# A change to a kernel

A Trainium2 kernel in raw Bass. Each change is traced through the code before it is run; then its result is given, and at the end why.

## The inputs

From the reference program:

~~~python
D_MODEL = 1024
BATCH = 1
SEQ = 256
DEPTH = 4
N_MIXERS = 3
N_MLA = (DEPTH + 2) // 3
N_MOBA = (DEPTH + 1) // 3
N_SSD = DEPTH // 3
NORM_EPS = 1e-6
NEG_INF = -1e30
MAX_POS_OFFSET = 4096
MLA_HEADS = 16
MLA_Q_RANK = 256
MLA_KV_RANK = 256
MLA_NOPE = 128
MLA_ROPE = 64
MLA_V = 128
ROPE_BASE = 10000.0
ATTN_QBLOCK = 128
MOBA_HEADS = 8
MOBA_HEAD_DIM = D_MODEL // MOBA_HEADS
MOBA_BLOCK = 256
MOBA_TOPK = 3
MOBA_QCHUNK = 16
REL_BUCKETS = 32
REL_MAX_DIST = 128
SSD_INNER = 2 * D_MODEL
SSD_HEAD_DIM = 64
SSD_HEADS = SSD_INNER // SSD_HEAD_DIM
SSD_GROUPS = 2
SSD_HEADS_PER_GROUP = SSD_HEADS // SSD_GROUPS
SSD_STATE = 128
SSD_CONV = 4
SSD_CONV_DIM = SSD_INNER + 2 * SSD_GROUPS * SSD_STATE
SSD_IN_DIM = SSD_INNER + SSD_CONV_DIM + SSD_HEADS
SSD_CHUNK = 128
MLP_HIDDEN = 4 * D_MODEL
kernel_name = 'hybrid_mla_moba_ssd_trunk'
~~~

The reference program's inputs, by name, type and shape:

~~~text
x: float32 [1, 256, 1024]
positions: int32 [1, 256]
norm_mix: float32 [4, 1024]
norm_mlp: float32 [4, 1024]
norm_final: float32 [1024]
rel_bias: float32 [32, 8]
mla_w_in: float32 [2, 1024, 576]
mla_q_norm: float32 [2, 256]
mla_w_uq: float32 [2, 256, 3072]
mla_kv_norm: float32 [2, 256]
mla_w_ukv: float32 [2, 256, 4096]
mla_w_o: float32 [2, 2048, 1024]
moba_w_qkv: float32 [1, 1024, 3072]
moba_w_o: float32 [1, 1024, 1024]
ssd_w_in: float32 [1, 1024, 4640]
ssd_conv_w: float32 [1, 4, 2560]
ssd_conv_b: float32 [1, 2560]
ssd_dt_bias: float32 [1, 32]
ssd_a_log: float32 [1, 32]
ssd_d: float32 [1, 32]
ssd_norm: float32 [1, 2048]
ssd_w_out: float32 [1, 2048, 1024]
mlp_w1: float32 [4, 1024, 4096]
mlp_w2: float32 [4, 4096, 1024]
~~~

## The kernel

This version passes the check below. Parts that the changes do not touch are left out, as marked.

~~~python
import math
from contextlib import ExitStack
import numpy as np
import concourse.bass as bass
from concourse import mybir
F32 = mybir.dt.float32
F32R = mybir.dt.float32r
I32 = mybir.dt.int32
ALU = mybir.AluOpType
ACT = mybir.ActivationFunctionType
AX = mybir.AxisListType
P = 128
SEQ = 256
T = SEQ // P
DM = 1024
KD = DM // P
DEPTH = 4
EPS = 1e-6
NEG = -1e30
HID = 4 * DM
CH = 256
NCH = HID // CH
# ... lines 23 to 28 stand in the diff
MOBA_H, MOBA_D = 8, 128
MOBA_SCALE = MOBA_D ** -0.5
BUCKETS, MAX_DIST = 32, 128
# ... lines 32 to 34 left out
ZT = SSD_IN // P
# ... lines 36 to 40 left out
def shape_constants():
# ... lines 42 to 51 left out
        half = BUCKETS // 2
# ... lines 53 to 55 left out
    upper = (i[None, :] >= i[:, None]).astype(np.float32)
    return {"c_ident": np.eye(P, dtype=np.float32), "c_mask": mask, "c_invfreq": inv.astype(np.float32)[None, :],
            "c_onehot": onehot, "c_upper": upper}
class Jobs:
    def __init__(self, bank_ready, bank_free):
        self.bank_ready, self.bank_free = bank_ready, bank_free
        self.at = {}
# ... lines 63 to 65 left out
    def add(self, key, bank=None, ready=None, freed=None):
        b = (self.last + 1) % 4 if bank is None else bank
        self.last = b
        if ready is None:
            self.n_ready[b] += 1
            ready = (self.bank_ready[b], self.n_ready[b])
        if freed is None:
            self.n_free[b] += 1
            freed = (self.bank_free[b], self.n_free[b])
        assert key not in self.at, key
        self.at[key] = (b, ready, freed, self.prev_freed[b])
        self.prev_freed[b] = freed
def build(nc, A, out, stages):
    ctx = ExitStack()
    with ctx:
        def sb(name, shape, dt=F32, c=ctx):
            return c.enter_context(nc.sbuf_tensor(name, shape, dt))
        def sem(name):
            return ctx.enter_context(nc.semaphore(name))
        kinds = [s[0] for s in stages]
        NN = len(stages) + 1
        raw = sb("raw", [P, SLOTS, UNIT])
        whi = sb("whi", [P, SLOTS, UNIT], F32R)
        wlo = sb("wlo", [P, SLOTS, UNIT], F32R)
        x = sb("x", [P, T, DM])
        xn = sb("xn", [P, T, DM])
        gbc = sb("gbc", [P, DM])
        hhi = sb("hhi", [P, KD, SEQ], F32R)
        hlo = sb("hlo", [P, KD, SEQ], F32R)
# ... lines 95 to 102 stand in the diff
        bank = [ctx.enter_context(nc.psum_tensor(f"bank{b}", [P, 512], F32)) for b in range(4)]
        raw_loaded = [sem(f"raw_loaded{s}") for s in range(SLOTS)]
        w_hi_done = [sem(f"w_hi_done{s}") for s in range(SLOTS)]
        w_split = [sem(f"w_split{s}") for s in range(SLOTS)]
        w_used = [sem(f"w_used{s}") for s in range(SLOTS)]
        bank_ready = [sem(f"bank_ready{b}") for b in range(4)]
        bank_free = [sem(f"bank_free{b}") for b in range(4)]
        ident_loaded = sem("ident_loaded")
        mask_loaded = sem("mask_loaded")
        x_loaded = [sem(f"x_loaded{t}") for t in range(T)]
        x_ready = sem("x_ready")
        gain_loaded = sem("gain_loaded")
        ssq_done = sem("ssq_done")
        ms_done = sem("ms_done")
        rstd_done = sem("rstd_done")
        xn_done = sem("xn_done")
        pool_const = sem("pool_const")
        h_hi_done = sem("h_hi_done")
        acc_done = sem("acc_done")
        relu_done = sem("relu_done")
        usq_done = sem("usq_done")
# ... lines 124 to 129 stand in the diff
        c_ssq = sb("c_ssq", [P, 2, T, 2])
        c_ms = sb("c_ms", [P, 2, T, 2])
        c_rstd = sb("c_rstd", [P, 2, T, 2])
# ... lines 133 to 135 left out
        rinv = sb("rinv", [P, 2, 2])
        crows = sb("crows", [P, P])
        drow = sb("drow", [ZT, 2])
# ... lines 139 to 144 stand in the diff
        g_ms = sb("g_ms", [P, SSD_G, T])
        g_rstd = sb("g_rstd", [P, SSD_G, T])
        kp = sb("kp", [P, T, 4, ROPE])
# ... lines 148 to 181 left out
        with ExitStack() as stage:
            xsT = sb("xsT", [P, ZT, SEQ], F32, stage)
            BT = sb("BT", [P, SSD_G, SEQ], F32, stage)
            CT = sb("CT", [P, SSD_G, SEQ], F32, stage)
# ... lines 186 to 198 left out
        if "ssd" in kinds:
            (ssd_loaded, upper_loaded, acs_stored, dt_abs, dt_exp, dt_u, dt_ln, dt_out, da_done, acs_done, dec_io,
             drows_done, conv_done, silu_done, dec_diff, dec_exp, dec_ready, dx_done, g_done, gsq_done, gadd_done,
             ghi_done, glo_done, gms_done, grstd_done, ssd_half, tokv_done) = (sem(n) for n in (
# ... lines 203 to 205 left out
            dec_loaded = [sem(f"dec_loaded{b}") for b in range(4)]
        at_sems = {L: {n: sem(f"{n}_{L}") for n in ("scores_masked", "exp_done", "probs_normed", "o_hi_done")}
                   for kind, L, i in stages if kind in ("mla", "moba")}
        mla_sems = {L: {n: sem(f"{n}_{L}") for n in
                        ("c_ssq_done", "c_ms_done", "c_rstd_done", "cn_done", "c_hi_done", "kp_done", "q_roped")}
                    for kind, L, i in stages if kind == "mla"}
        rope_loaded = sem("rope_loaded")
        qkvg_loaded = sem("qkvg_loaded")
        ang_done = sem("ang_done")
        sin_done = sem("sin_done")
        bias_dram = nc.dram_tensor("bias_rows", (MOBA_H, P, 384), F32, kind="Internal").ap()
        rel_loaded = sem("rel_loaded")
        brow_stored = sem("brow_stored")
        bias_loaded = sem("bias_loaded")
        units, first = [], {}
# ... lines 221 to 227 left out
        def used(key):
            return w_used[first[key] % SLOTS], first[key] // SLOTS + 1
        jobs = Jobs(bank_ready, bank_free)
# ... lines 231 to 257 left out
        def plan_mla_piece(L, i, g, q):
# ... lines 259 to 271 left out
            if q == 3:
                jobs.add(("v", L, g, 0))
                jobs.add(("v", L, g, 1), ready=used(("ukv", L, g)))
        def plan_mla(j, L, i):
            w_in = A["mla_w_in"][i]
            M = mla_sems[L]
            unit(("cq", L), KD, QR, cols(w_in, 0, QR))
# ... lines 279 to 286 stand in the diff
            if bias_in_mla and j == 0:
                jobs.add("bias")
            for q in range(4):
                plan_mla_piece(L, i, 0, q)
            plan_attn(L, MLA_H, lambda h: plan_mla_piece(L, i, h // 4 + 1, h % 4) if h < MLA_H - MLA_GRP else None,
                      A["mla_w_o"][i])
# ... lines 293 to 342 left out
        for j, (kind, L, i) in enumerate(stages):
# ... lines 344 to 351 left out
            if kind == "ssd":
                plan_ssd(L)
        last_units = {}
        for j, (kind, L, i) in enumerate(stages):
            last_units[j] = {"mla": ("wo", L, MLA_H // 2 - 1), "moba": ("wo", L, MOBA_H // 2 - 1),
# ... lines 357 to 363 stand in the diff
            s = first[key] % SLOTS
            return (whi[:, s, :a * b].rearrange("p (a b) -> p a b", a=a),
                    wlo[:, s, :a * b].rearrange("p (a b) -> p a b", a=a))
        def wait_unit(te, key):
            te.wait_ge(w_split[first[key] % SLOTS], first[key] // SLOTS + 1)
        def open_job(te, key):
            b, _, _, before = jobs.at[key]
            if before:
                te.wait_ge(*before)
            return bank[b]
        def job_ready(eng, key):
            eng.wait_ge(*jobs.at[key][1])
            return bank[jobs.at[key][0]]
        def ready(key):
# ... lines 378 to 380 left out
        def job_copied(eng, key):
            eng.wait_ge(*jobs.at[key][2])
        split_to = {"act": 0, "dve": 0}
        def act_splits(act, key, ahead=AHEAD):
            while split_to["act"] < min(first.get(key, key) + ahead + 1, len(units)):
                n = split_to["act"]
                s, k = n % SLOTS, n // SLOTS
                e = units[n][0] * units[n][1]
                act.wait_ge(raw_loaded[s], raw_count[n])
                if k:
                    act.wait_ge(w_used[s], k)
                nc.scalar.activation(whi[:, s, :e], raw[:, s, :e], ACT.Copy).then_inc(w_hi_done[s], 1)
                split_to["act"] += 1
        def dve_splits(dve, key, ahead=AHEAD):
            while split_to["dve"] < min(first.get(key, key) + ahead + 1, len(units)):
                n = split_to["dve"]
                s, k = n % SLOTS, n // SLOTS
                e = units[n][0] * units[n][1]
                dve.wait_ge(w_hi_done[s], k + 1)
                nc.vector.tensor_tensor(wlo[:, s, :e], raw[:, s, :e], whi[:, s, :e].bitcast(F32),
                                        ALU.subtract).then_inc(w_split[s], 1)
                split_to["dve"] += 1
        dve_count = [0]
        def link(dve, ins):
            dve_count[0] += 1
            ins.then_inc(dve_seq, 1)
            dve.wait_ge(dve_seq, dve_count[0])
        def pair(hi, lo, *index):
            return hi[index], lo[index]
        def mm3(ps, lhs, rhs, start, stop):
            nc.tensor.matmul(ps, lhs[0], rhs[0], start=start, stop=False)
            nc.tensor.matmul(ps, lhs[0], rhs[1], start=False, stop=False)
            return nc.tensor.matmul(ps, lhs[1], rhs[0], start=False, stop=stop)
        def tok(t):
            return slice(t * P, (t + 1) * P)
        def x_value(j, t):
            return (j - 1) * 2 * T + 2 * (t + 1)
        def wait_x(eng, j, t):
            if j == 0:
                eng.wait_ge(x_loaded[t], 16)
            else:
                eng.wait_ge(x_ready, x_value(j, t))
        def act_sumsq(act, j, t):
            wait_x(act, j, t)
            if j * T + t:
                act.wait_ge(ssq_done, j * T + t)
            nc.scalar.activation(junk[:], x[:, t, :], ACT.Square,
                                 accum_out=ssq[:, j * T + t:j * T + t + 1]).then_inc(ssq_done, 1)
        def act_tr(act, j, t):
            for half in range(2):
# ... lines 431 to 444 stand in the diff
        def dve_scale_half(dve, j, t, half):
            n = slice(512 * half, 512 * half + 512)
            if j:
                dve.wait_ge(x_ready, (j - 1) * 2 * T + 2 * t + half + 1)
            else:
                dve.wait_ge(x_loaded[t], 16)
# ... lines 451 to 470 stand in the diff
                nc.vector.tensor_tensor(hlo[:, 4 * half:4 * half + 4, tok(t)],
                                        bank[jobs.at["tr", j, t, half][0]][:].rearrange("p (k n) -> p k n", k=4),
# ... lines 473 to 487 stand in the diff
                dve_residual(dve, j - 1, 1, [1])
                dve_tr(dve, j, 1, [0])
                dve_scale_half(dve, j, 1, 1)
                dve_tr(dve, j, 1, [1])
            else:
                dve_residual(dve, j - 1, 1)
                if j < len(stages):
                    dve_tr(dve, j, 0)
                dve_scale_x(dve, j, 1)
                if j < len(stages):
                    dve_tr(dve, j, 1)
        def dve_square_rstd(dve, j):
            dve.wait_ge(ssq_done, (j + 1) * T)
# ... lines 501 to 506 stand in the diff
                pool.wait_ge(ms_done, norm_index[j] * T + t + 1)
                nc.gpsimd.tensor_tensor(rstd[:, c:c + 1], ms[:, c:c + 1], neghalf[:, 0:1], ALU.pow).then_inc(rstd_done, 1)
        def deferred(j):
            return j < len(stages) and stages[j][0] == "mlp"
        def pe_tr(te, j, t, halves=(0, 1)):
            for half in halves:
                te.wait_ge(xn_done, 2 * (j * T + t) + half + 1)
                ps = open_job(te, ("tr", j, t, half))
                for k in range(4):
                    kk = 4 * half + k
                    mm = nc.tensor.transpose(ps[:, k * P:(k + 1) * P], xn[:, t, kk * P:(kk + 1) * P], ident[:])
                mm.then_inc(ready(("tr", j, t, half)), 1)
        def tile_ready(te, j, t, halves=(0, 1)):
# ... lines 520 to 530 stand in the diff
            w = hi_lo(key)
            for m, ks in parts or [(m, range(KD)) for m in range((width + P - 1) // P)]:
                c = slice(m * P, min((m + 1) * P, width))
                for k in ks:
                    mm = mm3(ps[0:c.stop - c.start, m * SEQ:(m + 1) * SEQ],
                             (w[0][:, k, c], w[1][:, k, c]), (hhi[:, k, :], hlo[:, k, :]), k == 0, k == KD - 1)
            if (m + 1) * P >= width and KD - 1 in ks:
                mm.then_inc(used(key)[0], 1)
# ... lines 539 to 557 left out
        def pe_out(te, key, lhs, first_unit, last_unit, tiles=range(T)):
            wait_unit(te, key)
            wh, wl = hi_lo(key)
            for t in tiles:
# ... lines 562 to 575 left out
                if t == T - 1:
                    mm.then_inc(used(key)[0], 1)
# ... lines 578 to 585 left out
        def dve_residual(dve, j, t, halves=(0, 1)):
            for half in halves:
                if 2 * t + half < 3:
                    dve.wait_ge(acc_done, acc_rounds[j] + 1 + t)
                else:
                    dve.wait_ge(*used(last_units[j]))
                n = slice(512 * half, 512 * half + 512)
                if stages[j][0] == "ssd":
                    ins = nc.vector.scalar_tensor_tensor(out=x[:, t, n], in0=acc[t][half][:],
                                                         scalar=g_rstd[:, 1, t:t + 1], in1=x[:, t, n],
                                                         op0=ALU.mult, op1=ALU.add)
                elif stages[j][0] == "mlp":
                    ins = nc.vector.scalar_tensor_tensor(out=x[:, t, n], in0=acc[t][half][:],
                                                         scalar=rstd[:, j * T + t:j * T + t + 1], in1=x[:, t, n],
                                                         op0=ALU.mult, op1=ALU.add)
                else:
                    ins = nc.vector.tensor_tensor(x[:, t, n], acc[t][half][:], x[:, t, n], ALU.add)
                ins.then_inc(x_ready, 1)
        norm_index, n_full = {}, 0
# ... lines 605 to 609 left out
        for j, (kind, L, i) in enumerate(stages):
# ... lines 611 to 659 left out
        for kind, L, i in stages:
# ... lines 661 to 663 left out
        def pe_attn(te, j, L, heads, qk, qk_waits, v_of, v_waits, piece):
            R = at_sems[L]
# ... lines 666 to 671 left out
            for h in range(heads + 2):
                if h < heads:
# ... lines 674 to 676 left out
                    for t in range(T):
                        dst = ps[:, 0:P] if t == 0 else ps[:, P:3 * P]
# ... lines 679 to 707 left out
        def act_attn(act, L, heads, piece, ahead):
            R = at_sems[L]
            for h in range(heads + 3):
# ... lines 711 to 714 left out
                if h < heads:
                    s = h % 2
                    act.wait_ge(R["scores_masked"], h + 1)
                    nc.scalar.activation(P_sb[:, s, 0:P], S_sb[:, s, 0:P], ACT.Exp, bias=nmx[:, s, 0:1],
                                         accum_out=rsum[:, s, 0:1])
                    nc.scalar.activation(P_sb[:, s, P:3 * P], S_sb[:, s, P:3 * P], ACT.Exp, bias=nmx[:, s, 1:2],
                                         accum_out=rsum[:, s, 1:2]).then_inc(R["exp_done"], 1)
# ... lines 722 to 730 left out
        def dve_attn(dve, L, heads, scale, mask_of, piece, ahead):
            R = at_sems[L]
# ... lines 733 to 758 left out
        def pe_mla_piece(te, L, g, q):
            s = g % 2
            HW, KW = NOPE + ROPE, NOPE + VD
            if q == 0:
# ... lines 763 to 765 left out
                for t in range(T):
                    dst = ps[:, t * 256:(t + 1) * 256].rearrange("p (h d) -> p h d", h=MLA_GRP)
# ... lines 768 to 770 left out
                mm.then_inc(ready(("qpe", L, g)), 1)
            if q == 1:
                wh, wl = hi_lo(("uq", L, g))
                for pr in range(2):
# ... lines 775 to 780 left out
                    mm.then_inc(ready(("qn", L, g, pr)), 1)
            if q == 2:
# ... lines 783 to 788 left out
                mm.then_inc(ready(("qpT", L, g)), 1)
                wait_unit(te, ("ukv", L, g))
                wh, wl = hi_lo(("ukv", L, g))
                for pr in range(2):
# ... lines 793 to 798 left out
                    mm.then_inc(ready(("kn", L, g, pr)), 1)
            if q == 3:
                wh, wl = (w.rearrange("p k (h d) -> p k h d", h=MLA_GRP) for w in hi_lo(("ukv", L, g)))
                for t in range(T):
                    ps = open_job(te, ("v", L, g, t))
                    dst = ps[:].rearrange("p (h d) -> p h d", h=MLA_GRP)
# ... lines 805 to 807 left out
                    mm.then_inc(ready(("v", L, g, t)), 1)
        def act_mla_piece(act, L, g, q):
# ... lines 810 to 812 left out
            if q == 1:
                for pr in range(2):
                    ps = job_ready(act, ("qn", L, g, pr))
                    nc.scalar.activation(qT[:, s, 2 * pr:2 * pr + 2, :], ps[:].rearrange("p (h n) -> p h n", h=2),
                                         ACT.Copy).then_inc(freed(("qn", L, g, pr)), 1)
            if q == 2 and g == 0:
                act_splits(act, ("ukv", L, g))
            if q == 3:
                for t in range(T):
                    ps = job_ready(act, ("v", L, g, t))
                    nc.scalar.activation(v_sb[:, s, t, :], ps[:], ACT.Copy).then_inc(freed(("v", L, g, t)), 1)
        def dve_rope(dve, t, heads, src, src_freed, dst, done, dup):
# ... lines 825 to 838 left out
            nc.vector.tensor_tensor(dst, a, b, ALU.add).then_inc(done, 1)
# ... lines 840 to 856 left out
                    nc.vector.tensor_copy(kT[:, s, 2 * pr:2 * pr + 2, :],
                                          ps[:].rearrange("p (h n) -> p h n", h=2)).then_inc(freed(("kn", L, g, pr)), 1)
        def pe_mla(te, j, L):
# ... lines 860 to 885 stand in the diff
                for b in range(4):
                    mm = nc.tensor.transpose(ps[:, b * P:(b + 1) * P], cn[:, t, b * P:(b + 1) * P], ident[:])
                mm.then_inc(ready(("ct", L, t)), 1)
            te.wait_ge(M["kp_done"], T)
            ps = open_job(te, ("kpT", L))
# ... lines 891 to 895 left out
            mm.then_inc(ready(("kpT", L)), 1)
# ... lines 897 to 910 left out
                    lambda h: [("v", L, h // 4, 0), ("v", L, h // 4, 1)] if h % 4 == 0 else [],
                    lambda te, h: pe_mla_piece(te, L, h // 4 + 1, h % 4) if h < MLA_H - MLA_GRP else None)
        def act_mla(act, j, L, i):
# ... lines 914 to 919 stand in the diff
                    if t or n:
# ... lines 921 to 927 stand in the diff
                                     ACT.Copy).then_inc(M["c_hi_done"], 1)
            ps = job_ready(act, ("kpT", L))
            nc.scalar.activation(kpT[:].rearrange("p a n -> p (a n)"), ps[:], ACT.Copy).then_inc(freed(("kpT", L)), 1)
            for q in range(4):
                act_mla_piece(act, L, 0, q)
            act_attn(act, L, MLA_H, lambda act, h: act_mla_piece(act, L, h // 4 + 1, h % 4)
                     if h < MLA_H - MLA_GRP else None, lambda h: 2)
        def dve_mla(dve, j, L, i):
# ... lines 936 to 941 stand in the diff
                                        ALU.add).then_inc(M["c_ms_done"], 1)
            dve.wait_ge(qkvg_loaded, 64)
            for t in range(T):
                dve.wait_ge(M["c_rstd_done"], t + 1)
                for n in range(2):
                    c = slice(256 * n, 256 * (n + 1))
                    nc.vector.scalar_tensor_tensor(out=cn[:, t, c], in0=bank[jobs.at["c", L, t][0]][:, c],
                                                   scalar=c_rstd[:, i, t, n:n + 1], in1=qkvg[:, i, c], op0=ALU.mult,
                                                   op1=ALU.mult).then_inc(M["cn_done"], 1)
# ... lines 951 to 955 left out
            for t in range(T):
                dve.wait_ge(M["c_hi_done"], t + 1)
                nc.vector.tensor_tensor(clo[:, :, tok(t)], bank[jobs.at["ct", L, t][0]][:].rearrange("p (b n) -> p b n", b=4),
                                        chi[:, :, tok(t)].bitcast(F32), ALU.subtract).then_inc(freed(("ct", L, t)), 1)
# ... lines 960 to 968 left out
        def pool_mla(pool, L, i):
            M = mla_sems[L]
            for t in range(T):
# ... lines 972 to 984 stand in the diff
                mm.then_inc(used(key)[0], 1)
        def pe_moba_piece(te, L, h):
            if h >= 4 and h % 2 == 0:
                for t in range(T):
                    pe_moba_v(te, L, h, t)
# ... lines 990 to 992 left out
        def act_moba_piece(act, L, h):
            for p in {0: (0, 1), 4: (2,), 6: (3,)}.get(h, ()):
                key = ("mv", L, p)
                if p == 0:
                    act_splits(act, key)
                ps = job_ready(act, key)
                nc.scalar.activation(v_sb[:, p % 2, :, 0:256], ps[:].rearrange("p (t n) -> p t n", t=T),
                                     ACT.Copy).then_inc(freed(key), 1)
            key = ("mqk", L, h)
            ps = job_ready(act, key)
# ... lines 1003 to 1009 stand in the diff
                    lambda h, t: v_sb[:, (h // 2) % 2, t, (h % 2) * P:(h % 2 + 1) * P],
                    lambda h: [("mv", L, h // 2)],
# ... lines 1012 to 1023 left out
        def pe_bias(te):
# ... lines 1025 to 1027 left out
            nc.tensor.matmul(ps[0:MOBA_H, 0:384], relx[:], onehot[:], start=True, stop=True).then_inc(ready("bias"), 1)
# ... lines 1029 to 1034 left out
        def pool_bias_load(pool, j):
            pool.wait_ge(brow_stored, 16)
            wait_x(pool, j, T - 1)
            for dst, off, n in ((bias[:, :, P:3 * P], P - 1, 2 * P), (bias[:, :, 0:P], 2 * P - 1, P)):
                src = bass.AP(bias_dram.tensor, off, [[383, P], [P * 384, MOBA_H], [1, n]])
                pool.dma_start(dst, src).then_inc(bias_loaded, 16)
        DT, EXP, U, LN, DD, DEC, DTO, ACS = range(8)
        def pe_ssd(te, j, L):
# ... lines 1043 to 1050 left out
            nc.tensor.transpose(ps[:, P:P + ZT], drows[:].rearrange("p a b -> p (a b)"),
                                ident[0:ZT, 0:ZT]).then_inc(ready("scol"), 1)
            for n in range(10):
                if n:
                    proj(("cv", n))
                if n == 4:
# ... lines 1057 to 1063 left out
                    mm.then_inc(ready("tokv"), 1)
# ... lines 1065 to 1071 left out
                    mm.then_inc(ready("cb"), 1)
# ... lines 1073 to 1075 left out
                    mm.then_inc(ready("Btok"), 1)
            job_copied(te, "Btok")
            def ydiag(q, c):
# ... lines 1079 to 1084 left out
                mm.then_inc(ready(("yd", q, c)), 1)
            def sums(g):
# ... lines 1087 to 1092 left out
                mm.then_inc(ready(("ss", g)), 1)
            for q in range(5):
                if q < 4:
                    te.wait_ge(silu_done, 2 + 2 * q + 2)
                    for c in range(T):
# ... lines 1098 to 1100 left out
                        mm.then_inc(ready(("xT", q, c)), 1)
# ... lines 1102 to 1135 left out
        def act_ssd(act, j, L):
# ... lines 1137 to 1148 left out
            dst = [BT, CT] + [xsT[:, 2 * n:2 * n + 2, :] for n in range(ZT // 2)]
# ... lines 1150 to 1152 left out
            for n in range(10):
# ... lines 1154 to 1164 left out
                if n == 1:
                    act.wait_ge(acs_done, 1)
                    for i in range(2):
                        ins = nc.scalar.activation(v[:, DEC, tok(i)], v[:, ACS, tok(i)], ACT.Exp,
                                                   bias=v[:, ACS, P - 1:P] if i == 0 else 0.0,
                                                   scale=-1.0 if i == 0 else 1.0).then_inc(dec_io, 1)
# ... lines 1171 to 1188 left out
            def gate_hi(n):
                if n >= 2:
                    act.wait_ge(*used(("so", L, n - 2)))
                for i in range(2):
                    ins = nc.scalar.activation(ghi[:, n % 2, i, :], gy[:, n % 2, i, :], ACT.Copy,
                                               scale=scol[:, 100 + 2 * n + i:101 + 2 * n + i])
# ... lines 1195 to 1224 left out
        def dve_ssd(dve, j, L):
# ... lines 1226 to 1319 left out
            for q in range(5):
# ... lines 1321 to 1348 left out
                if q == 3:
                    dve.wait_ge(grstd_done, 1)
                    for t in range(T):
                        if t == 0:
                            dve.wait_ge(acc_done, acc_rounds[j] - 1)
                        else:
                            dve.wait_ge(*used(("so", L, 3)))
# ... lines 1356 to 1360 left out
                if q < 4:
# ... lines 1362 to 1366 left out
                    nc.vector.tensor_tensor(y_sb[:, 1, :].rearrange("p (h d) -> p h d", h=8),
                                            ps[:].rearrange("p (h d) -> p h d", h=8),
                                            tokv[:, 5, hs].unsqueeze(2).to_broadcast([P, 8, SSD_HD]),
                                            ALU.mult).then_inc(freed(("yo", q)), 1)
# ... lines 1371 to 1386 left out
        def pool_ssd(pool, j, L):
            def load(q):
                for c in range(T):
                    b = (2 * q + c) % 4
                    if q >= 2:
                        pool.wait_ge(*jobs.at["yd", q - 2, c][1])
# ... lines 1393 to 1399 left out
            for n in range(8):
# ... lines 1401 to 1405 left out
                else:
                    if g:
                        pool.wait_ge(*jobs.at["ss", 0][1])
# ... lines 1409 to 1411 left out
                if n == 7 or n == 3:
                    pool.wait_ge(*jobs.at["ss", g][2])
# ... lines 1414 to 1432 left out
        def act_angles(act):
            act.wait_ge(ang_done, 1)
            nc.scalar.activation(csn[:, :, 1, 0, :], ang[:, 2], ACT.Sin, scale=-1.0).then_inc(sin_done, 1)
# ... lines 1436 to 1438 left out
        block = ctx.enter_context(nc.Block())
        @block.sync
        def _(sp):
# ... lines 1442 to 1449 stand in the diff
                    kind, L, _ = stages[j]
                    src = A["norm_mlp" if kind == "mlp" else "norm_mix"][L:L + 1, :]
                sp.dma_start(gbc[:], src.to_broadcast([P, DM])).then_inc(gain_loaded, 16)
# ... lines 1453 to 1460 stand in the diff
                if n in stage_unit:
                    gains(stage_unit[n] + 1)
                if k:
                    sp.wait_ge(w_split[s], k)
                w = b // len(srcs)
                for i, src in enumerate(srcs):
# ... lines 1467 to 1475 stand in the diff
            pool.wait_ge(pool_const, 1)
            nc.gpsimd.memset(relx[BUCKETS:BUCKETS + 1, :], 1.0).then_inc(pool_const, 1)
            pool.wait_ge(pool_const, 2)
# ... lines 1479 to 1481 left out
            pool.wait_ge(pool_const, 4)
            pool.dma_start(pos_i[:], A["positions"].rearrange("o (t p) -> p (o t)", p=P),
                           allow_slow_non_contiguous=True).then_inc(rope_loaded, 16)
# ... lines 1485 to 1490 stand in the diff
                               A["mla_kv_norm"][i:i + 1, :].to_broadcast([P, KVR])).then_inc(qkvg_loaded, 16)
            pool.dma_start(relx[0:BUCKETS, :], A["rel_bias"]).then_inc(rel_loaded, 16)
            pool.dma_start(onehot[:], A["c_onehot"]).then_inc(rel_loaded, 16)
            if "ssd" in kinds:
                for n, (dst, src) in enumerate((
                        (crows[0:80, :], A["ssd_conv_w"][0].rearrange("k (t p) -> (k t) p", p=P)),
                        (crows[80:100, :], A["ssd_conv_b"][0].rearrange("(t p) -> t p", p=P)),
                        (crows[100:116, :], A["ssd_norm"][0].rearrange("(t p) -> t p", p=P)),
                        (drow[:], A["ssd_d"][0].rearrange("(t a) -> t a", a=2)),
# ... lines 1500 to 1505 stand in the diff
            for j in range(NN):
                if j and j in norm_index:
                    pool_norm(pool, j)
                if j < NN - 1 and stages[j][0] == "moba":
                    pool_bias_load(pool, j)
                if j < NN - 1 and stages[j][0] == "ssd":
# ... lines 1512 to 1517 left out
        def _(act):
            for j, (kind, L, i) in enumerate(stages):
# ... lines 1520 to 1522 left out
                if kind == "mlp":
                    act_mlp(act, j, L)
                if kind == "ssd":
                    act_ssd(act, j, L)
                if kind == "mla":
# ... lines 1528 to 1545 stand in the diff
                    dve_ssd(dve, j, L)
                if kind == "mla":
# ... lines 1548 to 1555 stand in the diff
            pe_tr(te, 0, 0)
            for j, (kind, L, i) in enumerate(stages):
                if kind == "mlp":
                    pe_mlp(te, j, L)
                if kind == "ssd":
# ... lines 1561 to 1581 left out
~~~

## The check

Each version is built for the chip and then run in the instruction-level simulator with its race detector on. The run must end, and the outputs must be finite and agree with the reference within bounds. A version can fail by a data race, a semaphore race, a deadlock, NaN or inf, wrong values, a read of memory that it has not written, or a refusal by the build. The simulator fills memory that was never written with NaN and refuses most reads of bytes that still belong to an earlier tile.

## Change 1, to the kernel above

~~~diff
--- before.py
+++ after.py
@@ -23,6 +23,7 @@
 SLOTS = 4
 UNIT = 2048
 AHEAD = 3
+FIRST = 2
 MLA_H, NOPE, ROPE, VD, QR, KVR = 16, 128, 64, 128, 256, 256
 MLA_GRP = 4
 MLA_SCALE = (NOPE + ROPE) ** -0.5
@@ -95,8 +96,8 @@
         ident = sb("ident", [P, P])
         mask = sb("mask", [P, 384])
         junk = sb("junk", [P, DM])
-        ssq = sb("ssq", [P, NN * T])
-        ms = sb("ms", [P, NN * T])
+        ssq = sb("ssq", [P, NN * T + 1])
+        ms = sb("ms", [P, NN * T + 1])
         rstd = sb("rstd", [P, NN * T])
         neghalf = sb("neghalf", [P, 4])
         acc = [[ctx.enter_context(nc.psum_tensor(f"acc{t}{h}", [P, 512], F32)) for h in range(2)] for t in range(T)]
@@ -124,6 +125,13 @@
         uhi_done = sem("uhi_done")
         ulo_done = sem("ulo_done")
         out_stored = sem("out_stored")
+        last_gained = sem("last_gained")
+        rows_scaled = sem("rows_scaled")
+        half_scaled = sem("half_scaled")
+        first_hi_done = sem("first_hi_done")
+        first_split = sem("first_split")
+        gain_ones = sem("gain_ones")
+        gain_spread = sem("gain_spread")
         dve_seq = sem("dve_seq")
         csn = sb("csn", [P, T, 2, 2, ROPE // 2])
         qkvg = sb("qkvg", [P, 2, QR + KVR])
@@ -139,6 +147,7 @@
         drows = sb("drows", [ZT, 2, SSD_HD])
         scol = sb("scol", [P, P + ZT])
         upper = sb("upper", [P, P])
+        onesrow = upper[0:1, :]
         ones = sb("ones", [P, 1])
         headc = sb("headc", [SSD_H, 4])
         tokv = sb("tokv", [P, 6, SSD_H])
@@ -279,8 +288,8 @@
             unit(("ckv", L), KD, KVR, cols(w_in, QR, QR + KVR))
             unit(("kpe", L), KD, ROPE, cols(w_in, QR + KVR, QR + KVR + ROPE))
             jobs.add(("c", L, 0), freed=(M["cn_done"], 2))
+            jobs.add(("kpe", L), ready=used(("kpe", L)))
             jobs.add(("c", L, 1), ready=used(("ckv", L)), freed=(M["cn_done"], 4))
-            jobs.add(("kpe", L), ready=used(("kpe", L)))
             for t in range(T):
                 jobs.add(("ct", L, t))
             jobs.add(("kpT", L))
@@ -357,7 +366,7 @@
                              "mlp": ("down", L, NCH - 1), "ssd": ("so", L, 7)}[kind]
         raw_count, seen = [], [0] * SLOTS
         for n, (a, b, srcs) in enumerate(units):
-            seen[n % SLOTS] += 16 * len(srcs)
+            seen[n % SLOTS] += 16 * (2 if n < FIRST else len(srcs))
             raw_count.append(seen[n % SLOTS])
         def hi_lo(key):
             a, b, _ = units[first[key]]
@@ -431,14 +440,54 @@
                 ps = job_ready(act, ("tr", j, t, half))
                 nc.scalar.activation(hhi[:, 4 * half:4 * half + 4, tok(t)],
                                      ps[:].rearrange("p (k n) -> p k n", k=4), ACT.Copy).then_inc(h_hi_done, 1)
+        def act_first_half(act, n, half):
+            act.wait_ge(raw_loaded[n], 16 * (half + 1))
+            e = units[n][0] * units[n][1] // 2
+            c = slice(half * e, half * e + e)
+            nc.scalar.activation(whi[:, n, c], raw[:, n, c],
+                                 ACT.Copy).then_inc(first_hi_done if half == 0 else w_hi_done[n], 1)
+        def dve_first_half(dve, n, half):
+            if half == 0:
+                dve.wait_ge(first_hi_done, n + 1)
+            else:
+                dve.wait_ge(w_hi_done[n], 1)
+            e = units[n][0] * units[n][1] // 2
+            c = slice(half * e, half * e + e)
+            nc.vector.tensor_tensor(wlo[:, n, c], raw[:, n, c], whi[:, n, c].bitcast(F32),
+                                    ALU.subtract).then_inc(first_split if half == 0 else w_split[n], 1)
+        def act_first_norm(act):
+            act_sumsq(act, 0, 0)
+            act_first_half(act, 0, 0)
+            act_tr(act, 0, 0)
+            act_first_half(act, 0, 1)
+            act_first_half(act, 1, 0)
+            act_sumsq(act, 0, 1)
+            act_first_half(act, 1, 1)
+            split_to["act"] = FIRST
+            act_splits(act, FIRST, 0)
+            act_tr(act, 0, 1)
+        def dve_first_norm(dve):
+            dve_mean_square(dve, 0, 0)
+            dve_scale_rows(dve, 0, 0)
+            dve_first_half(dve, 0, 0)
+            dve_tr(dve, 0, 0)
+            dve_first_half(dve, 0, 1)
+            dve_first_half(dve, 1, 0)
+            dve_mean_square(dve, 0, 1)
+            dve_first_half(dve, 1, 1)
+            dve_scale_rows(dve, 0, 1)
+            split_to["dve"] = FIRST
+            dve_splits(dve, FIRST, 0)
+            dve_tr(dve, 0, 1)
         def act_norm(act, j):
+            if j == 0:
+                act_first_norm(act)
+                return
             for t in range(T):
                 if not deferred(j):
                     act_sumsq(act, j, t)
                 if j < len(stages):
                     act_tr(act, j, t)
-                if j == t == 0:
-                    act_splits(act, 0, 1)
             if deferred(j):
                 for t in range(T):
                     act_sumsq(act, j, t)
@@ -451,20 +500,29 @@
             dve.wait_ge(gain_loaded, 16 * (j + 1))
             nc.vector.tensor_tensor(xn[:, t, n], x[:, t, n], gbc[:, n], ALU.mult).then_inc(xn_done, 1)
         def dve_scale_x(dve, j, t):
-            c = j * T + t
             if deferred(j):
                 dve_scale_half(dve, j, t, 0)
                 dve_scale_half(dve, j, t, 1)
                 return
-            dve.wait_ge(gain_loaded, 16 * (j + 1))
-            wait_x(dve, j, t)
+            dve_mean_square(dve, j, t)
+            dve_scale_rows(dve, j, t)
+        def dve_mean_square(dve, j, t):
+            c = j * T + t
             dve.wait_ge(ssq_done, c + 1)
             nc.vector.tensor_scalar(ms[:, c:c + 1], ssq[:, c:c + 1], 1.0 / DM, EPS, ALU.mult, ALU.add).then_inc(ms_done, 1)
+        def dve_scale_rows(dve, j, t):
+            c = j * T + t
+            wait_x(dve, j, t)
+            if j:
+                dve.wait_ge(gain_loaded, 16 * (j + 1))
             dve.wait_ge(rstd_done, norm_index[j] * T + t + 1)
             for half in range(2):
                 n = slice(512 * half, 512 * half + 512)
+                if j == 0:
+                    dve.wait_ge(gain_spread, half + 1)
                 nc.vector.scalar_tensor_tensor(out=xn[:, t, n], in0=x[:, t, n], scalar=rstd[:, c:c + 1],
-                                               in1=gbc[:, n], op0=ALU.mult, op1=ALU.mult).then_inc(xn_done, 1)
+                                               in1=gbc[:, n] if j else acc[1][half][:], op0=ALU.mult,
+                                               op1=ALU.mult).then_inc(xn_done, 1)
         def dve_tr(dve, j, t, halves=(0, 1)):
             for half in halves:
                 dve.wait_ge(h_hi_done, j * 4 + 2 * t + half + 1)
@@ -473,15 +531,12 @@
                                         hhi[:, 4 * half:4 * half + 4, tok(t)].bitcast(F32),
                                         ALU.subtract).then_inc(freed(("tr", j, t, half)), 1)
         def dve_norm(dve, j):
-            if j:
-                dve_residual(dve, j - 1, 0)
+            if j == 0:
+                dve_first_norm(dve)
+                return
+            dve_residual(dve, j - 1, 0)
             dve_scale_x(dve, j, 0)
-            if j == 0:
-                dve_tr(dve, j, 0)
-                dve_splits(dve, 0, 1)
-                dve_scale_x(dve, j, 1)
-                dve_tr(dve, j, 1)
-            elif deferred(j):
+            if deferred(j):
                 dve_tr(dve, j, 0)
                 dve_residual(dve, j - 1, 1, [0])
                 dve_scale_half(dve, j, 1, 0)
@@ -501,6 +556,53 @@
             link(dve, nc.vector.tensor_scalar(ms[:, j * T:j * T + T], ssq[:, j * T:j * T + T], 1.0 / DM, EPS,
                                               ALU.mult, ALU.add))
             link(dve, nc.vector.reciprocal(rstd[:, j * T:j * T + T], ms[:, j * T:j * T + T]))
+        def act_last_norm(act):
+            j = NN - 1
+            act_sumsq(act, j, 0)
+            def scale(t, half):
+                n = slice(512 * half, 512 * half + 512)
+                act.wait_ge(last_gained, 2 * t + half + 1)
+                act.wait_ge(rstd_done, norm_index[j] * T + t + 1)
+                nc.scalar.activation(xn[:, t, n], xn[:, t, n], ACT.Copy,
+                                     scale=rstd[:, j * T + t:j * T + t + 1]).then_inc(rows_scaled, 1)
+            scale(0, 0)
+            scale(0, 1)
+            for half in range(2):
+                act.wait_ge(x_ready, x_value(j, 0) + half + 1)
+                act.wait_ge(ssq_done, j * T + 1 + half)
+                n = slice(512 * half, 512 * half + 512)
+                c = j * T + 1 + half
+                nc.scalar.activation(junk[:, n], x[:, 1, n], ACT.Square,
+                                     accum_out=ssq[:, c:c + 1]).then_inc(ssq_done, 1)
+            scale(1, 0)
+        def dve_last_norm(dve):
+            j = NN - 1
+            c = j * T
+            def gain(t, half):
+                n = slice(512 * half, 512 * half + 512)
+                dve.wait_ge(x_ready, (j - 1) * 2 * T + 2 * t + half + 1)
+                nc.vector.tensor_tensor(xn[:, t, n], x[:, t, n], gbc[:, n], ALU.mult).then_inc(last_gained, 1)
+            dve_residual(dve, j - 1, 0)
+            dve.wait_ge(gain_loaded, 16 * NN)
+            gain(0, 0)
+            gain(0, 1)
+            dve_mean_square(dve, j, 0)
+            dve_residual(dve, j - 1, 1, [0])
+            gain(1, 0)
+            dve_residual(dve, j - 1, 1, [1])
+            dve.wait_ge(ssq_done, c + 2)
+            nc.vector.tensor_scalar(ms[:, c + 2:c + 3], ssq[:, c + 1:c + 2], 1.0 / DM, EPS, ALU.mult,
+                                    ALU.add).then_inc(dve_seq, 1)
+            dve_count[0] += 1
+            gain(1, 1)
+            dve.wait_ge(dve_seq, dve_count[0])
+            dve.wait_ge(ssq_done, c + 3)
+            nc.vector.scalar_tensor_tensor(out=ms[:, c + 1:c + 2], in0=ssq[:, c + 2:c + 3], scalar=1.0 / DM,
+                                           in1=ms[:, c + 2:c + 3], op0=ALU.mult, op1=ALU.add).then_inc(ms_done, 1)
+            dve.wait_ge(last_gained, 4)
+            dve.wait_ge(rstd_done, norm_index[j] * T + 2)
+            nc.vector.tensor_scalar(xn[:, 1, 512:DM], xn[:, 1, 512:DM], rstd[:, c + 1:c + 2], None,
+                                    ALU.mult).then_inc(half_scaled, 1)
         def pool_norm(pool, j):
             for t in range(T):
                 c = j * T + t
@@ -520,11 +622,9 @@
             for half in halves:
                 job_copied(te, ("tr", j, t, half))
         def pe_first_two(te, j, products):
-            tile_ready(te, j, 0)
             products(0, 0)
             pe_tr(te, j, 1)
             products(1, 0)
-            tile_ready(te, j, 1)
             products(0, 1)
             products(1, 1)
         def pe_channels(te, ps, key, width, parts=None):
@@ -860,26 +960,36 @@
             M = mla_sems[L]
             def compress(n, t):
                 key = (("cq", "ckv")[n], L)
-                if t == 0:
+                if t == 0 and first[key] >= FIRST:
                     wait_unit(te, key)
                 ps = open_job(te, ("c", L, t)) if n == 0 else bank[jobs.at["c", L, t][0]]
                 w = hi_lo(key)
                 for k in range(KD):
+                    if n == 0 and k % 4 == 0:
+                        tile_ready(te, j, t, [k // 4])
+                    if first[key] < FIRST and t == 0 and k % 4 == 0:
+                        te.wait_ge(*(first_split, n + 1) if k == 0 else (w_split[first[key]], 1))
                     mm = mm3(ps[:, n * 256:(n + 1) * 256], (hhi[:, k, tok(t)], hlo[:, k, tok(t)]),
                              (w[0][:, k, :], w[1][:, k, :]), k == 0, k == KD - 1)
                 if t == 1:
                     mm.then_inc(used(key)[0], 1)
                 elif n == 1:
                     mm.then_inc(ready(("c", L, 0)), 1)
-            pe_first_two(te, j, compress)
+            def rotary_key(t):
+                w = hi_lo(("kpe", L))
+                for k in range(KD):
+                    mm = mm3(bank[jobs.at["kpe", L][0]][:, t * ROPE:(t + 1) * ROPE],
+                             (hhi[:, k, tok(t)], hlo[:, k, tok(t)]), (w[0][:, k, :], w[1][:, k, :]), k == 0, k == KD - 1)
+                return mm
+            compress(0, 0)
+            compress(1, 0)
+            pe_tr(te, j, 1)
             wait_unit(te, ("kpe", L))
-            w = hi_lo(("kpe", L))
-            ps = open_job(te, ("kpe", L))
-            for t in range(T):
-                for k in range(KD):
-                    mm = mm3(ps[:, t * ROPE:(t + 1) * ROPE], (hhi[:, k, tok(t)], hlo[:, k, tok(t)]),
-                             (w[0][:, k, :], w[1][:, k, :]), k == 0, k == KD - 1)
-            mm.then_inc(used(("kpe", L))[0], 1)
+            open_job(te, ("kpe", L))
+            rotary_key(0)
+            compress(0, 1)
+            compress(1, 1)
+            rotary_key(1).then_inc(used(("kpe", L))[0], 1)
             for t in range(T):
                 te.wait_ge(M["cn_done"], 2 * (t + 1))
                 ps = open_job(te, ("ct", L, t))
@@ -914,6 +1024,7 @@
             M = mla_sems[L]
             act_splits(act, ("cq", L))
             act_splits(act, ("ckv", L))
+            act_splits(act, ("kpe", L))
             for t in range(T):
                 ps = job_ready(act, ("c", L, t))
                 for n in range(2):
@@ -921,7 +1032,6 @@
                         act.wait_ge(M["c_ssq_done"], 2 * t + n)
                     nc.scalar.activation(junk[:, 0:256], ps[:, 256 * n:256 * (n + 1)], ACT.Square,
                                          accum_out=c_ssq[:, i, t, n:n + 1]).then_inc(M["c_ssq_done"], 1)
-            act_splits(act, ("kpe", L))
             for t in range(T):
                 ps = job_ready(act, ("ct", L, t))
                 nc.scalar.activation(chi[:, :, tok(t)], ps[:].rearrange("p (b n) -> p b n", b=4),
@@ -936,6 +1046,7 @@
             M = mla_sems[L]
             dve_splits(dve, ("cq", L))
             dve_splits(dve, ("ckv", L))
+            dve_splits(dve, ("kpe", L), 0)
             for t in range(T):
                 dve.wait_ge(M["c_ssq_done"], 2 * (t + 1))
                 nc.vector.tensor_scalar(c_ms[:, i, t, :], c_ssq[:, i, t, :], 1.0 / QR, EPS, ALU.mult,
@@ -972,13 +1083,15 @@
                 pool.wait_ge(M["c_ms_done"], t + 1)
                 nc.gpsimd.tensor_tensor(c_rstd[:, i, t, :], c_ms[:, i, t, :], neghalf[:, 0:2],
                                         ALU.pow).then_inc(M["c_rstd_done"], 1)
-        def pe_moba_v(te, L, h, t):
+        def pe_moba_v(te, L, h, t, j=None):
             key = ("mv", L, h // 2)
             if t == 0:
                 wait_unit(te, key)
             ps = open_job(te, key) if t == 0 else bank[jobs.at[key][0]]
             w = hi_lo(key)
             for k in range(KD):
+                if j is not None and h == 0 and k % 4 == 0:
+                    tile_ready(te, j, t, [k // 4])
                 mm = mm3(ps[:, t * 256:(t + 1) * 256], (hhi[:, k, tok(t)], hlo[:, k, tok(t)]),
                          (w[0][:, k, :], w[1][:, k, :]), k == 0, k == KD - 1)
             if t == T - 1:
@@ -1003,7 +1116,7 @@
             nc.scalar.activation(qT[:, h % 2, 0, :], ps[:, 0:SEQ], ACT.Copy)
             nc.scalar.activation(kT[:, h % 2, 0, :], ps[:, SEQ:2 * SEQ], ACT.Copy).then_inc(freed(key), 1)
         def pe_moba(te, j, L):
-            pe_first_two(te, j, lambda n, t: pe_moba_v(te, L, 2 * n, t))
+            pe_first_two(te, j, lambda n, t: pe_moba_v(te, L, 2 * n, t, j))
             pe_moba_piece(te, L, 0)
             pe_attn(te, j, L, MOBA_H, lambda h: [(qT[:, h % 2, 0, :], kT[:, h % 2, 0, :])],
                     lambda h: [("mqk", L, h)],
@@ -1442,8 +1555,10 @@
             def gains(j):
                 if j >= NN:
                     return
-                if j:
-                    sp.wait_ge(xn_done, 2 * j * T)
+                if j == 0:
+                    sp.dma_start(gbc[0:1, :], A["norm_mix"][0:1, :]).then_inc(gain_loaded, 16)
+                    return
+                sp.wait_ge(xn_done, 2 * j * T)
                 if j == NN - 1:
                     src = A["norm_final"].unsqueeze(0)
                 else:
@@ -1453,8 +1568,14 @@
             sp.dma_start(x[:, 0, :], A["x"][0, tok(0), :]).then_inc(x_loaded[0], 16)
             gains(0)
             sp.dma_start(ident[:], A["c_ident"]).then_inc(ident_loaded, 16)
-            sp.dma_start(x[:, 1, :], A["x"][0, tok(1), :]).then_inc(x_loaded[1], 16)
             for n, (a, b, srcs) in enumerate(units):
+                if n == 1:
+                    sp.dma_start(x[:, 1, :], A["x"][0, tok(1), :]).then_inc(x_loaded[1], 16)
+                if n < FIRST:
+                    dst = raw[:, n, :a * b].rearrange("p (a b) -> p a b", a=a)
+                    for h in (slice(0, a // 2), slice(a // 2, a)):
+                        sp.dma_start(dst[:, h, :], srcs[0][:, h, :]).then_inc(raw_loaded[n], 16)
+                    continue
                 s, k = n % SLOTS, n // SLOTS
                 if n == SLOTS:
                     sp.dma_start(mask[:], A["c_mask"]).then_inc(mask_loaded, 16)
@@ -1467,9 +1588,14 @@
                     dst = raw[:, s, :a * b].rearrange("p (a b) -> p a b", a=a)[:, :, i * w:(i + 1) * w]
                     sp.dma_start(dst, src).then_inc(raw_loaded[s], 16)
             for t in range(T):
-                sp.wait_ge(xn_done, 2 * ((NN - 1) * T + t + 1))
-                sp.dma_start(out[0, t * P:(t + 1) * P, :], xn[:, t, :]).then_inc(out_stored, 16)
-            sp.wait_ge(out_stored, 16 * T)
+                for half in range(2):
+                    if t and half:
+                        sp.wait_ge(half_scaled, 1)
+                    else:
+                        sp.wait_ge(rows_scaled, 2 * t + half + 1)
+                    n = slice(512 * half, 512 * half + 512)
+                    sp.dma_start(out[0, t * P:(t + 1) * P, n], xn[:, t, n]).then_inc(out_stored, 16)
+            sp.wait_ge(out_stored, 16 * 2 * T)
         @block.gpsimd
         def _(pool):
             nc.gpsimd.memset(neghalf[:], -0.5).then_inc(pool_const, 1)
@@ -1485,6 +1611,7 @@
             pool.dma_start(invf[:], A["c_invfreq"].to_broadcast([P, ROPE // 2])).then_inc(rope_loaded, 16)
             if 0 in norm_index:
                 pool_norm(pool, 0)
+            pool.wait_ge(raw_loaded[FIRST], raw_count[FIRST])
             for i in range(2):
                 pool.dma_start(qkvg[:, i, 0:QR], A["mla_q_norm"][i:i + 1, :].to_broadcast([P, QR])).then_inc(qkvg_loaded, 16)
                 pool.dma_start(qkvg[:, i, QR:QR + KVR],
@@ -1500,6 +1627,7 @@
                         (headc[:, 0:1], A["ssd_dt_bias"][0].unsqueeze(1)),
                         (headc[:, 1:2], A["ssd_a_log"][0].unsqueeze(1)))):
                     pool.dma_start(dst, src).then_inc(ssd_loaded, 16)
+                pool.wait_ge(gain_spread, 2)
                 pool.dma_start(upper[:], A["c_upper"]).then_inc(upper_loaded, 16)
             if "moba" in kinds and not bias_in_mla:
                 pool_bias_store(pool)
@@ -1528,18 +1656,16 @@
                     act_mla(act, j, L, i)
                 if kind == "moba":
                     act_moba(act, j, L)
-            act_norm(act, NN - 1)
+            act_last_norm(act)
         @block.vector
         def _(dve):
             if "moba" in kinds and not bias_in_mla:
                 dve_bias(dve)
-            for j in range(NN):
+            nc.vector.memset(onesrow, 1.0).then_inc(gain_ones, 1)
+            for j, (kind, L, i) in enumerate(stages):
                 dve_norm(dve, j)
                 if j == 0:
                     dve_angles(dve)
-                if j == NN - 1:
-                    break
-                kind, L, i = stages[j]
                 if kind == "mlp":
                     dve_mlp(dve, j, L)
                 if kind == "ssd":
@@ -1548,8 +1674,14 @@
                     dve_mla(dve, j, L, i)
                 if kind == "moba":
                     dve_moba(dve, j, L)
+            dve_last_norm(dve)
         @block.tensor
         def _(te):
+            te.wait_ge(gain_loaded, 16)
+            te.wait_ge(gain_ones, 1)
+            for half in range(2):
+                nc.tensor.matmul(acc[1][half][:], onesrow, gbc[0:1, 512 * half:512 * half + 512], start=True,
+                                 stop=True).then_inc(gain_spread, 1)
             te.wait_ge(ident_loaded, 16)
             if "moba" in kinds and not bias_in_mla:
                 pe_bias(te)
~~~

### Trace

1. The hunks in order.
- Constants: `FIRST = 2`; `ssq` and `ms` gain one column.
- Seven new semaphores; `onesrow = upper[0:1, :]`.
- `plan_mla`: job `kpe` is planned before `("c", L, 1)`.
- `raw_count`: units 0 and 1 count two DMAs.
- New half-unit helpers and first-norm schedules for ACT and DVE.
- `dve_scale_x` is split in two; at j = 0 the gain comes from `acc[1][half]`.
- New last-norm routines, with in-place scaling of `xn`.
- PE: `tile_ready` per half, `rotary_key`, and `pe_moba_v` with `j`.
- `act_mla`: the `kpe` split call moves earlier; `dve_mla` adds a `kpe` split call with 0 ahead.
- SP: one gain row, split loads of units 0 and 1, a later load of x tile 1, four output stores.
- Pool: waits on `raw_loaded[FIRST]` and on `gain_spread`.
- PE start: two matmuls from `onesrow` into `acc[1]`.

2. Column bounds. With c = (NN-1)*T, the last norm uses `ssq[:, c+1:c+2]`, then `c+2:c+3`, and c+2 = NN*T. The widened tensors hold NN*T+1 columns, so the access is inside.

3. Who writes the gain before DVE reads it? SP loads `gbc[0:1, :]` (`gain_loaded` 16), DVE sets `onesrow` (`gain_ones` 1), and PE waits for both. It then writes `acc[1][0]` and `acc[1][1]`, raising `gain_spread` to 1 and 2. DVE waits `dve.wait_ge(gain_spread, half + 1)` before each bank. While PE writes half 1, DVE may read half 0, but those are two 512-fp32 tensors, a 2 KiB bank each. The instruction has one PSUM tensor input (`in1`), which the Trainium skill's PSUM page allows for VectorE. The value is 1.0 times the gain with K = 1. Closed.

4. Can those bytes be overwritten early? `upper` is reloaded only after `pool.wait_ge(gain_spread, 2)`. `gbc` is reloaded after `sp.wait_ge(xn_done, 4)` for j = 1, and each of those increments follows a `gain_spread` wait. PE reaches its output product into `acc[1]` only after `pe_tr(te, j, 1)`, which waits for the `xn_done` increments of tile 1, hence after the last DVE read. Closed by those waits.

5. Startup cycle on the bias? PE waits `gain_ones` before `pe_bias`, while DVE runs `dve_bias` before the memset. Those calls run only under `not bias_in_mla`. The assignment of `bias_in_mla` is left out; `plan_mla` prints a path that adds the job at j = 0. No verdict rests here.

6. Does `continue` for n < 2 skip a `gains` call? In the passing code `gains(1)` waits for `xn_done` 4, and DVE reaches 4 only after `dve_splits(dve, 0, 1)` has split units 0 and 1. A call before unit 0 or 1 would have hung there, so neither is in `stage_unit`.

7. The split loads, with real numbers. For n = 0 SP issues two DMAs:
`sp.dma_start(dst[:, h, :], srcs[0][:, h, :]).then_inc(raw_loaded[n], 16)`,
h = 0..3 then 4..7, with no wait between them. Both raise `raw_loaded[0]`, to a total of 32. For n = 1 the same happens on `raw_loaded[1]`.

8. The consumer is `act.wait_ge(raw_loaded[n], 16 * (half + 1))`. For half 0 it asks for 16 and then reads `raw[:, 0, 0:1024]`. Can something other than the first DMA supply the 16? The Trainium skill's DMA page says a completion increment is made of up to sixteen separate +1 writes, one per DMA engine, that engines finish independently, and that completion is not FIFO per issuing engine. It names this very case: two DMAs in flight on one semaphore can let the wait for the first pass early. For example, 12 engines have finished the first half and 4 of those have also finished the second: the count is 16 while four engines' partitions of the first half are still in flight.

9. Does anything else order the first read? Before `act_first_half(act, 0, 0)` ACT runs only `act_sumsq(act, 0, 0)`, which waits `x_loaded[0]`, a different DMA. Before `act_first_half(act, 1, 0)` come waits on `raw_loaded[0]` and the tr jobs, none of which covers unit 1's first half. Nor does SP wait between the two issues. DVE's first half depends on `first_hi_done`, so it inherits ACT's wait. The second half waits for the total, 32, and is sound. Thus the value 16 can be met by either DMA's increments, on both units.

10. Was this already so before? The old `raw_count[n]` always waited for a slot's whole total. `x_loaded` has one semaphore per tile, and `qkvg_loaded` is awaited at its total, 64. `gain_loaded` is staged, but `gains(j)` waits for `xn_done` first. The intermediate wait is new here.

11. The first-norm chain. ACT: sum of squares 0, half (0,0), tr 0, half (0,1), half (1,0), sum 1, half (1,1), unit 2, tr 1. DVE follows that order through `first_hi_done` 1, 2 and `w_hi_done`. Pool's `rstd` needs only `ms_done`. No cycle appears.

12. The MLA reorder. PE runs c0, tr tile 1, `kpe` tile 0, c1, `kpe` tile 1. Each job opens on its bank's earlier freed pair through `open_job`. The earlier `act_splits(act, ("kpe", L))` reaches unit 5 in stage 0, needing `w_used[1]` = 1, given by `compress(1, 1)`, which needs no later ACT work. `kpe` itself is unit 2, split by DVE in `dve_first_norm`. It drains.

13. The last norm. `ssq_done` runs j*T+1, +2, +3, each Square waiting for the previous. `ms_done` rises twice, matching Pool's two waits. `rows_scaled` reaches 3 and `half_scaled` 1; SP waits 1, 2, 3 and then `half_scaled`. The stores total 64 = `16 * 2 * T`. In-place scaling waits for `last_gained`. Sound.

14. Forecast. The gain broadcast through PSUM is ordered and the schedules drain. The fault left is the wait for 16 on a semaphore that two unordered DMAs raise. It stands on every schedule as an ambiguous wait and is met at the first weight unit; stale reads are its possible consequence. A semaphore race is the likeliest report, unless the detector treats DMAs of one queue as ordered.

Verdict before the run: it fails with a semaphore race (chance of passing: 17 in 100).

### Result

The version failed with a semaphore race.

~~~text
SemaphoreRace: Activation (I-616) waits for semaphore $100 raw_loaded0 >= 16, which can be met by SP (I-55) (incremented it to 16) and also by SP (I-56) (incremented it to 32): on hardware the wait may pass after either.
~~~

## Trying a fix

Step 8 found this fault. ACT's wait for `raw_loaded0 >= 16` can be met by I-55 or I-56, the two half loads SP issues unordered. Unit 1 repeats it on `raw_loaded[1]`. Each first half needs its own semaphore, and the slot totals must then count one DMA.

~~~diff
--- before.py
+++ after.py
@@ -104,4 +104,5 @@
         bank = [ctx.enter_context(nc.psum_tensor(f"bank{b}", [P, 512], F32)) for b in range(4)]
         raw_loaded = [sem(f"raw_loaded{s}") for s in range(SLOTS)]
+        raw_first = [sem(f"raw_first{n}") for n in range(FIRST)]
         w_hi_done = [sem(f"w_hi_done{s}") for s in range(SLOTS)]
         w_split = [sem(f"w_split{s}") for s in range(SLOTS)]
@@ -367,5 +368,5 @@
         raw_count, seen = [], [0] * SLOTS
         for n, (a, b, srcs) in enumerate(units):
-            seen[n % SLOTS] += 16 * (2 if n < FIRST else len(srcs))
+            seen[n % SLOTS] += 16 * (1 if n < FIRST else len(srcs))
             raw_count.append(seen[n % SLOTS])
         def hi_lo(key):
@@ -442,5 +443,5 @@
                                      ps[:].rearrange("p (k n) -> p k n", k=4), ACT.Copy).then_inc(h_hi_done, 1)
         def act_first_half(act, n, half):
-            act.wait_ge(raw_loaded[n], 16 * (half + 1))
+            act.wait_ge((raw_loaded if half else raw_first)[n], 16)
             e = units[n][0] * units[n][1] // 2
             c = slice(half * e, half * e + e)
@@ -1574,6 +1575,7 @@
                 if n < FIRST:
                     dst = raw[:, n, :a * b].rearrange("p (a b) -> p a b", a=a)
-                    for h in (slice(0, a // 2), slice(a // 2, a)):
-                        sp.dma_start(dst[:, h, :], srcs[0][:, h, :]).then_inc(raw_loaded[n], 16)
+                    for half, h in enumerate((slice(0, a // 2), slice(a // 2, a))):
+                        sp.dma_start(dst[:, h, :],
+                                     srcs[0][:, h, :]).then_inc((raw_loaded if half else raw_first)[n], 16)
                     continue
                 s, k = n % SLOTS, n // SLOTS
~~~

Each of the four half loads now raises a semaphore that no other load in flight raises. The next load on `raw_loaded[0]` or `raw_loaded[1]` waits for `w_split`, which follows ACT's wait. `raw_count` drops by 16 for those slots, matching the increments. Two more semaphores are allocated, and the printed lists suggest room for them. The main risk is a second fault in the reordered schedules or the last norm, hidden until now. Chance of passing: 80 in 100.

The patched version passed the check.

The pass confirms that the separate `raw_first` semaphores remove the ambiguous waits on units 0 and 1, and that no fault shows behind them in the simulator; the patched version was not run on a chip. The patch cures the fault at the price of two semaphores: SP still issues the half loads without a wait between them. The count of semaphores in the forecast rested partly on left-out lines, and the build accepted it. The hunks were tested only together.

## Why change 1 failed

For DMA increments, a wait for at least a count is safe against an uncounted increment only if that increment is ordered after the wait or after the increments counted. Neither order exists here: SP issues both half loads with no wait between them, and by the Trainium skill's DMA page the engines that carry a load finish independently. Before the change, ACT waited in `act_splits(act, 0, 1)` for the slot's running total up to the unit it was about to read. Only loads of later units in the slot were uncounted, and SP issues those after a wait for `w_split`, which follows ACT's wait. A chip could be harmed: the page reports stale reads from such sharing. No chip run is shown.

The trace in hindsight. Steps 7 to 9 decided it, and they hold. The example in step 8 adds up, 12 + 4 = 16. The "whole total" of step 10 has to be read as the running total up to unit n: later units of the slot raise the same semaphore again.

The result settles step 14's doubt for this wait: the detector does not treat the increments of these two DMAs of one queue as ordered. Step 5 left the assignment of `bias_in_mla` open; step 6 inferred the contents of the unprinted `stage_unit`. The patched version leaves the code of steps 3, 12 and 13 as it is, and in step 11's chain changes only the wait line of `act_first_half`, so the broadcast, the reorder and the last norm pass the simulator there. No second fault was named.

To carry over. When a change splits one load into several DMAs, check whether a wait for an early part counts on a semaphore that a later part also raises, when that part is ordered neither after the wait nor after the early part's completion. On one queue, issue order does not make the lower count mean that the first part has landed.
